# A change to a kernel

A Trainium2 kernel in Tile for eight cores. Each change is traced through the code before it is run; then its result is given, and at the end why.

## The inputs

From the reference program:

~~~python
D_MODEL = 1024
BATCH = 1
SEQ = 2048
DEPTH = 2
MEM_LEN = 256
MIX_W = D_MODEL
GROUP_W = MIX_W // 4
N_FOX_HEADS = 4
N_SB_HEADS = 4
N_MLA_HEADS = 4
N_MEM_HEADS = 4
HEAD_DIM = GROUP_W // 4
MLA_Q_RANK = 256
MLA_KV_RANK = 128
MLA_NOPE = HEAD_DIM
MLA_ROPE = 32
MLA_V = GROUP_W // N_MLA_HEADS
ROPE_THETA = 10000.0
BLOCK_Q = 128
LN_EPS = 1e-5
RMS_EPS = 1e-6
FOX_FORGET_BIAS_INIT = 3.0
DEEPNORM_ALPHA = (2 * DEPTH) ** 0.25
DEEPNORM_BETA = (8 * DEPTH) ** -0.25
SPLIT_SIZES = (GROUP_W, GROUP_W, GROUP_W, N_FOX_HEADS,
               GROUP_W, GROUP_W, GROUP_W,
               MLA_Q_RANK, MLA_KV_RANK, MLA_ROPE,
               GROUP_W,
               MIX_W)
IN_COLS = sum(SPLIT_SIZES)
kernel_name = 'hybrid_fox_stickbreak_mla_memory_deepnorm'
_drawn_inputs = setup_float32
def setup_float32(seed: int = 0) -> dict:
    key = jax.random.key(0)
    ks = jax.random.split(key, 18)
    f32 = jnp.float32
    nrm = lambda k, shape: jax.random.normal(k, shape, f32)
    return {
        'x': nrm(ks[0], (BATCH, SEQ, D_MODEL)),
        'mem': nrm(ks[1], (BATCH, MEM_LEN, D_MODEL)),
        'ln_in_g': 1.0 + 0.02 * nrm(ks[2], (D_MODEL,)),
        'ln_in_b': 0.02 * nrm(ks[3], (D_MODEL,)),
        'mem_ln_g': 1.0 + 0.02 * nrm(ks[4], (D_MODEL,)),
        'mem_ln_b': 0.02 * nrm(ks[5], (D_MODEL,)),
        'w_in': nrm(ks[6], (DEPTH, D_MODEL, IN_COLS)) * D_MODEL ** -0.5,
        'b_forget': FOX_FORGET_BIAS_INIT + 0.1 * nrm(ks[7], (DEPTH, N_FOX_HEADS)),
        'mla_q_norm_g': 1.0 + 0.02 * nrm(ks[8], (DEPTH, MLA_Q_RANK)),
        'w_mla_q_up': nrm(ks[9], (DEPTH, MLA_Q_RANK, N_MLA_HEADS * (MLA_NOPE + MLA_ROPE))) * MLA_Q_RANK ** -0.5,
        'mla_kv_norm_g': 1.0 + 0.02 * nrm(ks[10], (DEPTH, MLA_KV_RANK)),
        'w_mla_kv_up': nrm(ks[11], (DEPTH, MLA_KV_RANK, N_MLA_HEADS * (MLA_NOPE + MLA_V))) * MLA_KV_RANK ** -0.5,
        'w_mem_kv': nrm(ks[12], (DEPTH, D_MODEL, 2 * GROUP_W)) * D_MODEL ** -0.5,
        'w_out': nrm(ks[13], (DEPTH, MIX_W, D_MODEL)) * (MIX_W ** -0.5 * DEEPNORM_BETA),
        'ln_g': 1.0 + 0.02 * nrm(ks[14], (DEPTH, D_MODEL)),
        'ln_b': 0.02 * nrm(ks[15], (DEPTH, D_MODEL)),
    }
def setup_float32(seed=0):
    import zlib
    import numpy as np
    out = dict(_drawn_inputs(seed))
    spreads = {}
    factors = {'mem': 3.798,
     'ln_in_g': 2.77,
     'ln_in_b': 2.906,
     'mem_ln_g': 8.0,
     'mem_ln_b': 8.0,
     'b_forget': 64.0,
     'mla_q_norm_g': 8.0,
     'w_mla_q_up': 3.846,
     'mla_kv_norm_g': 8.0,
     'w_mla_kv_up': 3.198,
     'w_mem_kv': 3.494}
    for name, (base, spread) in spreads.items():
        noise = np.random.default_rng([zlib.crc32(name.encode()), seed]).standard_normal(out[name].shape)
        drawn = base * np.exp(spread * noise) if base else spread * noise
        out[name] = __import__('jax').numpy.asarray(drawn.astype(out[name].dtype))
    for name, factor in factors.items():
        out[name] = (out[name] * factor).astype(out[name].dtype)
    return out
def setup_inputs():
    return {k: jnp.asarray(v).astype(jnp.bfloat16) for k, v in setup_float32(0).items()}
~~~

## The kernel

This version passes the check below. Parts that the changes do not touch are left out, as marked.

~~~python
import numpy as np
from concourse import bass, mybir
from concourse.replica_groups import get_cc_xor_peer_info
F32 = mybir.dt.float32
F16 = mybir.dt.float16
I32 = mybir.dt.int32
BF = mybir.dt.bfloat16
AF = mybir.ActivationFunctionType
ALU = mybir.AluOpType
AX = mybir.AxisListType
GROUPS = [list(range(8))]
NEG = -1.0e30
ALPHA = 4 ** 0.25
MLA_SCALE = 96 ** -0.5
LCOLS = dict(fq=0, fk=256, fv=512, sq=772, sk=1028, sv=1284, cq=1540, ckv=1796, kr=1924, mq=1956, gate=2212)
def input_shard_spec():
    return {}
def _tables():
    p = np.arange(128)
    R, m = p // 16, p % 16
    key = 8 * m + R
    tneg = np.where(key[:, None] >= key[None, :], -1.0, 0.0).astype(np.float16)
    tri = np.where(key[:, None] <= key[None, :], 1.0, 0.0).astype(np.float32)
    mq = np.arange(128)
    m2 = np.zeros((8, 128, 8, 128), np.float32)
    mt = np.zeros((8, 3, 128, 2, 32), np.float32)
    for c in range(8):
        vis = (8 * np.arange(128)[None, None, :] + np.arange(8)[None, :, None]) <= (8 * mq[:, None, None] + c)
        m2[c] = np.where(vis, 0.0, NEG)
# ... lines 30 to 48 left out
    m2 = m2.reshape(8, 128, 8, 8, 16).transpose(0, 1, 2, 4, 3)
    return tneg, tri, m2.reshape(8, 128, 1024).astype(bf), mt.reshape(8, 3, 128, 64).astype(bf), cs
def kernel(tc, ins, outs):
# ... lines 52 to 55 left out
    d_tneg = nc.inline_tensor(tneg_np, name="c_tneg")
    d_tri = nc.inline_tensor(tri_np, name="c_tri")
    d_m2 = nc.inline_tensor(m2_np, name="c_mtwo")
    d_mt = nc.inline_tensor(mt_np, name="c_mt")
    d_cs = nc.inline_tensor(cs_np, name="c_cs")
    eye = np.eye(128, dtype=np.float32)
    d_i32 = nc.inline_tensor(eye, name="c_eyef")
    d_i16 = nc.inline_tensor(eye.astype(np.float16), name="c_eyeh")
    d_ibf = nc.inline_tensor(eye.astype(ml_dtypes.bfloat16), name="c_eyeb")
    pid = nc.partition_id()
    from contextlib import ExitStack, nullcontext
    with ExitStack() as es:
        cp = es.enter_context(tc.sbuf_pool(name="consts", bufs=1))
        wp = es.enter_context(tc.sbuf_pool(name="weights", bufs=8))
        pp = es.enter_context(tc.sbuf_pool(name="persist", bufs=1))
        tp = es.enter_context(tc.sbuf_pool(name="temps", bufs=2))
        big = es.enter_context(tc.psum_pool(name="big", bufs=2))
        psp = es.enter_context(tc.psum_pool(name="psp", bufs=4))
        def ps_tile(dt=F32, n=512):
            return psp.tile([128, n], dt, tag="ps", name="ps")
        def big_tile():
            return big.tile([128, 1024], F32, tag="big", name="bigt")
        i32 = cp.tile([128, 128], F32, name="i32")
        i16 = cp.tile([128, 128], F16, name="i16")
        ibf = cp.tile([128, 128], BF, name="ibf")
        tneg = cp.tile([128, 128], F16, name="tneg")
        nones = cp.tile([128, 128], F16, name="nones")
        tri = cp.tile([128, 128], F32, name="tri")
        ones32 = cp.tile([128, 128], F32, name="ones32")
        m2 = cp.tile([128, 1024], BF, name="m2")
        mt = cp.tile([128, 3, 64], BF, name="mt")
        cosr = cp.tile([128, 256], F32, name="cosr")
        sinr = cp.tile([128, 256], F32, name="sinr")
        powe = cp.tile([128, 2], F32, name="powe")
        ones16c = cp.tile([128, 16], F32, name="ones16c")
# ... lines 91 to 94 left out
        xt = tp.tile([128, 2, 1024], BF, tag="fourA", name="xt", bufs=1)
        memx = tp.tile([32, 1024], BF, tag="QL", name="memx", bufs=1)
        xv = ins["x"].rearrange("b (m c) d -> b c m d", c=8)
        for b in range(2):
            nc.sync.dma_start(out=xt[:, b, :], in_=xv[0, bass.ds(pid, 1), b * 128:(b + 1) * 128, :].rearrange("o p d -> (o p) d"))
        nc.scalar.dma_start(out=i32[:], in_=d_i32[:, :])
        gv = cp.tile([64, 128], BF, name="gv")
        gw = cp.tile([16, 128], BF, name="gw")
        gv32 = cp.tile([64, 128], F32, name="gv32")
        gT = cp.tile([128, 80], F32, name="gT")
        vecs = [("mem_ln_g", None, 8), ("mem_ln_b", None, 8), ("ln_g", 0, 8), ("ln_b", 0, 8),
# ... lines 106 to 111 stand in the diff
        nc.scalar.activation(out=warm[:], in_=warm[:], func=AF.Exp)
# ... lines 113 to 121 stand in the diff
        gq, gkv = cols[4:6], cols[6:8]
        nc.vector.memset(powe[:], -0.5)
# ... lines 124 to 142 stand in the diff
        VF, VM = VX[:, 0], VX[:, 1]
        VS = pp.tile([128, 16, 256], F16, name="VS")
        QF = pp.tile([128, 4, 256], F16, name="QF")
        QM = pp.tile([128, 4, 256], F16, name="QM")
        QE = pp.tile([128, 4, 256], F16, name="QE")
        QS = pp.tile([128, 4, 256], F16, name="QS")
        KEs = [pp.tile([128, 4, 8, 32], F16, name="KE")] * 2
        KEL = pp.tile([128, 4, 8, 32], F16, name="KEL")
        VEs = [pp.tile([128, 2, 260], F16, name="VE")] * 2
        Vm = [pp.tile([128, 2, n], F16, name="Vm" + s) for s, n in (("f", 260), ("s", 256), ("m", 260))]
        spg = pp.tile([128, 16, 4], F32, name="spg")
        VEm = [pp.tile([32, 260], F16, name="VEm%d" % i) for i in range(2)]
        NPT = 2
        PTs = [pp.tile([128, 3072], F16, name="PT%d" % i) for i in range(NPT)]
        pt_i = [0]
        KFf = KF[:].rearrange("p h r m -> p h (r m)")
        KSf = KS[:].rearrange("p h r m -> p h (r m)")
        def next_pt():
# ... lines 161 to 171 stand in the diff
            return ap.rearrange("p (h e) -> p h e", e=64)
        def pt_pair(PT, j):
            if j < 4:
                return PT[:, 0:2048].rearrange("p (t w) -> p t w", t=8)[:, 2 * j:2 * j + 2, 32 * j:256]
            return PT[:, 2048:3072].rearrange("p (t w) -> p t w", t=8)[:, 2 * j - 8:2 * j - 6, 32 * j - 128:128]
        def pt_blk(PT, t, b):
            if t < 8:
                return PT[:, t * 256 + b * 128:t * 256 + b * 128 + 128]
            return PT[:, 2048 + (t - 8) * 128:2048 + (t - 7) * 128]
        for l in range(2):
# ... lines 182 to 191 stand in the diff
            for i in range(2):
                nc.sync.dma_start(out=QF[65 + i:66 + i].rearrange("o h m -> o (h m)"), in_=d_row[:, 0:1024])
        def wslot(l, c0, n, eng=None):
            t = wp.tile([128, 2080], BF, tag="w", name="w")
            v = t[:, 0:8 * n].rearrange("p (k n) -> p k n", k=8)
            (eng or nc.sync).dma_start(out=v, in_=ins["w_in"][l, :, c0:c0 + n].rearrange("(k p) c -> p k c", p=128))
            return v
        def rsqrt(x, n):
# ... lines 200 to 203 left out
            nc.vector.tensor_scalar(out=yi, in0=yi, scalar1=-1, scalar2=0x5F375A86, op0=ALU.mult, op1=ALU.add)
            xh = tp.tile([128, 2], F32, name="xh")
            nc.vector.tensor_scalar(out=xh[:, 0:n], in0=x, scalar1=-0.5, scalar2=None, op0=ALU.mult)
            for _ in range(2):
                if n == 1:
                    nc.vector.scalar_tensor_tensor(out=t[:, 0:1], in0=y[:, 0:1], scalar=y[:, 0:1], in1=xh[:, 0:1], op0=ALU.mult, op1=ALU.mult)
                else:
                    nc.vector.tensor_tensor(out=t[:, 0:n], in0=y[:, 0:n], in1=y[:, 0:n], op=ALU.mult)
# ... lines 212 to 218 stand in the diff
                nc.vector.bn_stats(out=st[0:P, i, :], in_=src[:, i * 512:(i + 1) * 512])
            nc.vector.bn_aggr(out=mv[0:P, :], in_=st[0:P])
            if not pool:
                nc.vector.tensor_scalar(out=mv[:, 1:2], in0=mv[:, 1:2], scalar1=eps, scalar2=None, op0=ALU.add)
                return mv, rsqrt(mv[:, 1:2], 1), None
            rs = tp.tile([128, 1], F32, name="rs")
            nc.gpsimd.tensor_scalar(out=rs[0:P], in0=mv[0:P, 1:2], scalar1=eps, scalar2=None, op0=ALU.add)
# ... lines 226 to 232 stand in the diff
                for b in range(2):
                    nc.tensor.transpose(out=ps[:, b * 128:(b + 1) * 128], in_=n[:, b, kt * 128:(kt + 1) * 128], identity=i32[:])
                tmp = n[:, :, kt * 128:(kt + 1) * 128]
                hk = hi[:, kt, :].rearrange("p (b m) -> p b m", b=2)
# ... lines 237 to 239 left out
                (nc.gpsimd if kt % 3 == 1 else nc.vector).tensor_tensor(out=lk, in0=tmp, in1=hk, op=ALU.subtract)
        def transpose_mid(n, b, hi, g, bb):
            c = slice(128 * b, 128 * b + 128)
            for k4 in range(2):
                ps = ps_tile()
                for i in range(4):
                    kt = 4 * k4 + i
                    nc.tensor.transpose(out=ps[:, i * 128:(i + 1) * 128], in_=n[:, kt * 128:(kt + 1) * 128], identity=i32[:])
                for i in range(4):
                    kt = 4 * k4 + i
                    if b == 0 or i % 2:
                        nc.vector.tensor_scalar(out=hi[:, kt, c], in0=ps[:, i * 128:(i + 1) * 128], scalar1=g[:, kt:kt + 1], scalar2=bb[:, kt:kt + 1], op0=ALU.mult, op1=ALU.add)
                    else:
                        nc.scalar.activation(out=hi[:, kt, c], in_=ps[:, i * 128:(i + 1) * 128], func=AF.Identity, bias=bb[:, kt:kt + 1], scale=g[:, kt:kt + 1])
        def projT(ps_ap, wv, c0, hs):
            n = 8 * len(hs)
            i = 0
            for hT in hs:
                for kt in range(8):
                    nc.tensor.matmul(ps_ap, lhsT=wv[:, kt, c0:c0 + 128], rhs=hT[:, kt, :], start=(i == 0), stop=(i == n - 1))
                    i += 1
# ... lines 261 to 271 left out
        def split_heads(ps, hi, lo, hp, scale, perm=False):
            for e in range(2):
                h = 2 * hp + e
                if perm:
                    nc.scalar.mul(out=aperm(hi[0:64, h, :]), in_=tperm(ps[64 * e:64 * e + 64, 0:256]), mul=scale)
                else:
                    nc.scalar.mul(out=hi[0:64, h, :], in_=ps[64 * e:64 * e + 64, 0:256], mul=scale)
            if lo is not None:
                hu = tp.tile([128, 256], F16, name="hu", bufs=1)
                nc.scalar.mul(out=hu[:], in_=ps[:, 0:256], mul=scale)
                lu = tp.tile([128, 256], F16, name="lu", bufs=1)
                nc.vector.scalar_tensor_tensor(out=lu[:], in0=ps[:, 0:256], scalar=scale, in1=hu[:], op0=ALU.mult, op1=ALU.subtract)
                for e in range(2):
                    nc.vector.tensor_copy(out=lo[0:64, 2 * hp + e, :], in_=lu[64 * e:64 * e + 64, :])
# ... lines 286 to 313 left out
        def st_pairs(h, terms, msk, PT, extra=None, packed=None):
            for js in JG:
# ... lines 316 to 318 left out
                for j in js:
                    W = 256 - 32 * j
                    for i in range(2):
                        t = 2 * j + i
                        dst = ps[:, offs[t] - base:offs[t] - base + W]
# ... lines 324 to 328 left out
                for q, j in enumerate(js):
                    W = 256 - 32 * j
# ... lines 331 to 375 left out
        def pv_sb(h, P, half):
            e, kt = h % 2, 2 + h // 2
            ps = ps_tile()
            nt = 8 * (half + 1)
            for t in range(nt):
                W = sbw(half, t // 2)
                nc.tensor.matmul(ps[:, 128 - W:128], lhsT=VS[:, t, 128 * (h // 2):128 * (h // 2) + 128], rhs=P[:, offB[half, t]:offB[half, t] + W],
# ... lines 383 to 385 left out
            nc.vector.scalar_tensor_tensor(out=mixT[N, kt, c], in0=ps[N, 0:128], scalar=0.5 / ALPHA, in1=sg[N, h // 2, c], op0=ALU.mult, op1=ALU.mult)
        n0 = tp.tile([128, 2, 1024], F32, tag="U", name="n0", bufs=1)
        hT = pp.tile([128, 8, 256], F16, name="hT")
        hTl = tp.tile([128, 8, 256], F16, tag="hl", name="hTl", bufs=1)
        with tc.manual_schedule(engines={mybir.EngineType.Pool, mybir.EngineType.DVE}):
# ... lines 391 to 407 stand in the diff
                for i, c in enumerate(sq):
                    nc.tensor.matmul(pq[:, b:b + 1], lhsT=c[:, b * 128:(b + 1) * 128], rhs=ones32[:, 0:1], start=(i == 0), stop=(i == len(sq) - 1))
            rq = tp.tile([128, 2], F32, name="rq")
            nc.vector.tensor_scalar(out=rq[:], in0=pq[:, 0:2], scalar1=1.0 / n, scalar2=1e-6, op0=ALU.mult, op1=ALU.add)
            rq = rsqrt(rq[:], 2)
# ... lines 413 to 421 stand in the diff
            if l == 0:
# ... lines 423 to 429 stand in the diff
            for kt in range(8):
                nc.tensor.transpose(out=ps[:, kt * 32:(kt + 1) * 32], in_=mn[:, 0, kt * 128:(kt + 1) * 128], identity=i32[0:32, 0:32])
            tmp = tp.tile([128, 256], F32, tag="csq", name="mtmp", bufs=1)
            for kt in range(8):
                nc.vector.tensor_scalar(out=tmp[:, kt * 32:(kt + 1) * 32], in0=ps[:, kt * 32:(kt + 1) * 32], scalar1=gmem[:, kt:kt + 1], scalar2=bmem[:, kt:kt + 1], op0=ALU.mult, op1=ALU.add)
            nc.scalar.copy(out=mT[:, 0].rearrange("p k m -> p (k m)"), in_=tmp[:])
            nc.vector.tensor_tensor(out=mT[:, 1].rearrange("p k m -> p (k m)"), in0=tmp[:], in1=mT[:, 0].rearrange("p k m -> p (k m)"), op=ALU.subtract)
            def part(l):
                wmk = wp.tile([128, 2080], BF, tag="w", name="w")[:, 0:2048].rearrange("p (k n) -> p k n", k=8)
                wmv = wp.tile([128, 2080], BF, tag="w", name="w")[:, 0:2048].rearrange("p (k n) -> p k n", k=8)
                with tc.issue_after(frows[0].ins) if l == 1 else nullcontext():
                    nc.sync.dma_start(out=wmk, in_=ins["w_mem_kv"][l, :, 0:256].rearrange("(k p) c -> p k c", p=128))
                    nc.sync.dma_start(out=wmv, in_=ins["w_mem_kv"][l, :, 256:512].rearrange("(k p) c -> p k c", p=128))
                nn = 2 if l == 0 else 1
                for cg in range(2):
                    ps = ps_tile()
                    for i in range(nn):
                        for kt in range(8):
                            nc.tensor.matmul(ps[:, 0:32], lhsT=wmk[:, kt, cg * 128:(cg + 1) * 128], rhs=mT[:, i, kt, :], start=(i == 0 and kt == 0), stop=(i == nn - 1 and kt == 7))
                    for e in range(2):
                        src = ps[64 * e:64 * e + 64, 0:32].rearrange("p (k a) -> p a k", k=2)
                        hi = KEm[0:64, l, 2 * cg + e, :].rearrange("p (a k) -> p a k", k=2)
                        nc.scalar.copy(out=hi, in_=src)
                        if l == 0:
                            nc.vector.tensor_tensor(out=KEmL[0:64, 2 * cg + e, :].rearrange("p (a k) -> p a k", k=2), in0=src, in1=hi, op=ALU.subtract)
                ps = ps_tile()
                for kt in range(8):
                    nc.tensor.matmul(ps[0:32, 0:256], lhsT=mT[:, 0, kt, :], rhs=wmv[:, kt, :], start=(kt == 0), stop=(kt == 7))
                nc.vector.tensor_copy(out=vheads(VEm[l][:]), in_=vsrc(ps[0:32, 0:256]))
            return part
# ... lines 460 to 462 left out
        class Front:
            def __init__(self, l):
# ... lines 465 to 477 left out
                self.KSm = tp.tile([128, 2, 256], F16, name="KSm", bufs=1)
# ... lines 479 to 488 left out
            def pairT(self, w, b):
                ps = ps_tile()
                for hp in range(2):
                    for kt in range(8):
                        nc.tensor.matmul(ps[:, hp * 128:(hp + 1) * 128], lhsT=w[:, kt, hp * 128:(hp + 1) * 128], rhs=hT[:, kt, b * 128:(b + 1) * 128], start=(kt == 0), stop=(kt == 7))
                return ps[:, 0:256].rearrange("p (g t a) -> p g a t", g=2, a=16)
            def kf(self, b):
                ps = self.pairT(self.wKF, b)
                dst = self.KFm[:].rearrange("p (g e) (a t) -> p g e a t", e=2, t=16)
                for e in range(2):
                    nc.scalar.copy(out=dst[0:64, :, e, :, 8 * b:8 * b + 8], in_=ps[64 * e:64 * e + 64])
            def ks(self, b):
                ps = self.pairT(self.wKS, b)
                nc.scalar.copy(out=self.KSm[:].rearrange("p g (a t) -> p g a t", t=16)[:, :, :, 8 * b:8 * b + 8], in_=ps)
            def ckv(self, b):
                n = 8 * len(self.hs)
                for c in range(2):
                    for i in range(n):
                        nc.tensor.matmul(self.bt[:, 512 * c + 128 * b:512 * c + 128 * b + 128], lhsT=self.wckv[:, i % 8, c * 128:(c + 1) * 128],
                                         rhs=self.hs[i // 8][:, i % 8, b * 128:(b + 1) * 128], start=(i == 0), stop=(i == n - 1))
        for l in range(2):
            split = l == 0
            KE, VE = KEs[l][:].rearrange("p h r m -> p h (r m)"), VEs[l]
            hs = [hT, hTl] if split else [hT]
            hi_only = [hT]
# ... lines 514 to 520 stand in the diff
            def wearly(i, c0, n=256):
                if l == 0 or i < 0:
                    v = wp.tile([128, 2080], BF, tag="w", name="w")[:, 0:2048].rearrange("p (k n) -> p k n", k=8)
                else:
                    v = U[:, 8192 + 2048 * i:10240 + 2048 * i].bitcast(BF).rearrange("p (k n) -> p k n", k=8)
                if c0 is not None:
                    nc.sync.dma_start(out=v, in_=ins["w_in"][l, :, c0:c0 + 256].rearrange("(k p) c -> p k c", p=128))
                return v
            wkvu = tp.tile([128, 512], BF, name="wkvu", bufs=1)
            nc.sync.dma_start(out=wkvu[:], in_=ins["w_mla_kv_up"][l])
            wqu = tp.tile([128, 2, 512], BF, name="wqu", bufs=1)
            with tc.issue_after(pw0.ins):
                nc.gpsimd.memset(wqu[:, :, 384:512], 0.0)
            nc.sync.dma_start(out=wqu[:, :, 0:384], in_=ins["w_mla_q_up"][l].rearrange("(k p) c -> p k c", p=128))
            wqr = tp.tile([128, 2, 2, 128], BF, name="wqr", bufs=1)
            with tc.issue_after(pw0.ins):
                for s in range(2):
                    for k in range(2):
                        dst = wqr[:, s, k, :].rearrange("p (h e) -> p h e", h=4)
                        src = wqu[:, k, 0:384].rearrange("p (h e) -> p h e", h=4)
                        if s == 0:
                            nc.gpsimd.tensor_copy(out=dst, in_=src[:, :, 64:96])
# ... lines 543 to 554 stand in the diff
            KML = U[:, 8192:16384].rearrange("p (h r m) -> p h r m", h=4, r=8)
            KMf = U[:, 0:8192].rearrange("p (h f) -> p h f", h=4)
            KMLf = U[:, 8192:16384].rearrange("p (h f) -> p h f", h=4)
            shared = [KF[0:64], KS[:], VF, VS[:], VM, spg[:], U[0:96, 0:16384 if split else 8192]]
            if l == 0:
                shared += [KEL[0:64]]
            shared += [KEs[l][0:64], VEs[l][:]]
            waits = []
            with tc.collective(replica_groups=GROUPS, shared_outs=shared, sems=5) as cc:
                def bcast(sem, dst, src, pat, acq, **kw):
                    inc = cc.remote_dma_broadcast_einops(dst, src, remote_sem=cc.sems[sem], repeat=pat, **kw)
                    waits.append((sem, inc, acq))
# ... lines 567 to 574 left out
                def bcast_v(sem, Vall, Vmine, acq):
                    for b in range(2):
                        bcast(sem, Vall[:, 8 * b:8 * b + 8, :], Vmine[:, b, :], "R (t m) f -> S (R m) t f", acq, sizes=dict(m=16))
                if l == 1:
                    mem_send(1, bcast, 4)
                sp, KFm, KSm, bt = front.sp, front.KFm, front.KSm, front.bt
                pck = bt[:, 0:256]
                for b in range(l, 2):
                    front.vf(b, False)
                nc.vector.tensor_tensor(out=sp[:], in0=sp[:], in1=bfor[:, l, :].unsqueeze(1).to_broadcast([128, 2, 4]), op=ALU.add)
                nc.scalar.activation(out=sp[:], in_=sp[:], func=AF.Softplus, scale=-1.0)
                for b in range(2):
                    bcast(0, spg[:, 8 * b:8 * b + 8, :], sp[:, b, :], "R (t m) f -> S (R m) t f", spg[:], sizes=dict(m=16))
                for b in range(l, 2):
                    front.kf(b)
                bcast(1, KF[0:64], KFm[0:64], "R p h f -> S p h R f", KF[0:64])
                bcast_v(1, VF, Vm[0], VF)
                for b in range(l, 2):
                    front.ckv(b)
                cs = tp.tile([128, 256], F32, tag="th", name="cskv", bufs=1)
                nc.scalar.square(out=cs[:], in_=pck)
                KMm = tp.tile([128, 2, 4, 256], F16, tag="KMm", name="KMm", bufs=1)
                r1 = tp.tile([128, 256], F32, tag="r1", name="r1", bufs=1)
                r2 = tp.tile([128, 256], F32, tag="csq", name="r2", bufs=1)
                nc.vector.tensor_tensor(out=r1[64:96, :], in0=bt[64:96, 512:768], in1=cosr[64:96, :], op=ALU.mult)
                nc.vector.tensor_tensor(out=r2[64:96, :], in0=bt[96:128, 512:768], in1=sinr[96:128, :], op=ALU.mult)
                nc.vector.tensor_tensor(out=r1[64:96, :], in0=r1[64:96, :], in1=r2[64:96, :], op=ALU.add)
                for h in range(4):
                    nc.scalar.copy(out=aperm(KMm[64:96, 0, h, :]), in_=tperm(r1[64:96, :]))
                if split:
                    for h in range(4):
                        nc.vector.tensor_tensor(out=aperm(KMm[64:96, 1, h, :]), in0=tperm(r1[64:96, :]), in1=aperm(KMm[64:96, 0, h, :]), op=ALU.subtract)
                for b in range(l, 2):
                    front.ks(b)
                for b in range(2):
# ... lines 610 to 617 stand in the diff
                nc.tensor.matmul(psF[:, 0:64].rearrange("p (h t) -> p h t", h=4), lhsT=tri[:], rhs=sv, start=True, stop=True)
                psF2 = ps_tile()
                nc.tensor.matmul(psF2[:, 0:64].rearrange("p (h t) -> p h t", h=4), lhsT=ones32[:], rhs=sv, start=True, stop=True)
                Fi = tp.tile([128, 64], F32, name="Fi")
                for h in range(4):
                    nc.vector.tensor_tensor_scan(out=Fi[:, h * 16:(h + 1) * 16], data0=ones16c[:], data1=psF2[:, h * 16:(h + 1) * 16], initial=0.0, op0=ALU.mult, op1=ALU.add)
                Ft = tp.tile([128, 64], F32, name="Ft")
                nc.vector.tensor_tensor(out=Ft[:], in0=Fi[:], in1=psF2[:, 0:64], op=ALU.subtract)
                nc.vector.tensor_tensor(out=Ft[:], in0=Ft[:], in1=psF[:, 0:64], op=ALU.add)
                Fh = tp.tile([128, 2, 64], F16, name="Fh")
                nc.vector.tensor_scalar(out=Fh[:, 0, :], in0=Ft[:], scalar1=1.0 / 64, scalar2=None, op0=ALU.mult)
                nc.vector.scalar_tensor_tensor(out=Fh[:, 1, :], in0=Ft[:], scalar=1.0 / 64, in1=Fh[:, 0, :], op0=ALU.mult, op1=ALU.subtract)
                with nc.allow_non_contiguous_dma(reason="forget rows"):
                    for i in range(2):
# ... lines 632 to 640 stand in the diff
                    nc.vector.tensor_tensor(out=ckh[:, 1, :], in0=cn[:], in1=ckh[:, 0, :], op=ALU.subtract)
                for h in range(4):
                    ps = ps_tile()
                    for i in range(ns):
                        nc.tensor.matmul(ps[:, 0:256], lhsT=wkvu[:, h * 128:(h + 1) * 128], rhs=ckh[:, i, :], start=(i == 0), stop=(i == ns - 1))
                    nc.scalar.copy(out=aperm(KMm[0:64, 0, h, :]), in_=tperm(ps[0:64, 0:256]))
                    if split:
                        nc.vector.tensor_tensor(out=aperm(KMm[0:64, 1, h, :]), in0=tperm(ps[0:64, 0:256]), in1=aperm(KMm[0:64, 0, h, :]), op=ALU.subtract)
                wv_ap = wkvu[:].rearrange("p (h e) -> p h e", h=4)[:, :, 64:128]
                for b in range(2):
                    ps = ps_tile()
                    for i in range(ns):
                        nc.tensor.matmul(ps[:, 0:256].rearrange("p (h e) -> p h e", h=4), lhsT=ckh[:, i, b * 128:(b + 1) * 128], rhs=wv_ap, start=(i == 0), stop=(i == ns - 1))
                    nc.vector.tensor_copy(out=vheads(Vm[2][:, b, :]), in_=vsrc(ps[:, 0:256]))
                bcast(2, KM[0:96], KMm[0:96, 0], "R p h f -> S p h R f", U[0:96, 0:8192])
# ... lines 656 to 666 stand in the diff
                nc.sync.dma_start(out=U[96:128, 0:8192], in_=d_kmr[:, :])
# ... lines 668 to 688 stand in the diff
                for hp in range(2):
                    ps = ps_tile()
                    projT(ps[:, 0:256], wQS, hp * 128, hi_only)
                    for e in range(2):
                        nc.scalar.mul(out=QS[64 * e:64 * e + 64, 2 * hp + e, :], in_=ps[64 * e:64 * e + 64, 0:256], mul=0.125)
            def rms_cq():
# ... lines 695 to 701 stand in the diff
            QML = tp.tile([128, 4, 256], F16, tag="QL2", name="QML", bufs=1)
            if split:
                nc.vector.memset(QML[96:128], 0.0)
            def qup(ps_ap, wap):
                i = 0
                for s in range(ns):
                    for k in range(2):
                        nc.tensor.matmul(ps_ap, lhsT=wap(k), rhs=cqh[:, s, k, :], start=(i == 0), stop=(i == 2 * ns - 1))
                        i += 1
            def qup_nope():
                for h in range(4):
                    ps = ps_tile()
                    qup(ps[:, 0:256], lambda k: wqu[:, k, h * 96:h * 96 + 128])
                    nc.scalar.mul(out=QM[0:64, h, :], in_=ps[0:64, 0:256], mul=MLA_SCALE)
                    if split:
                        nc.vector.scalar_tensor_tensor(out=QML[0:64, h, :], in0=ps[0:64, 0:256], scalar=MLA_SCALE, in1=QM[0:64, h, :], op0=ALU.mult, op1=ALU.subtract)
            def qup_rope():
                psu = ps_tile()
                qup(psu[:, 0:256], lambda k: wqr[:, 0, k, :])
                pss = ps_tile()
# ... lines 722 to 724 left out
                nc.vector.scalar_tensor_tensor(out=r1[:], in0=psu[:, 0:256], scalar=MLA_SCALE, in1=cosr[:], op0=ALU.mult, op1=ALU.mult)
                nc.vector.scalar_tensor_tensor(out=r2[:], in0=pss[:, 0:256], scalar=MLA_SCALE, in1=sinr[:], op0=ALU.mult, op1=ALU.mult)
# ... lines 727 to 762 left out
            def mem_head(h):
                ps = ps_tile()
                for kt in range(2):
                    tm = [(KE, QE)]
                    if split:
                        tm += [(KE, QEL), (KEL[:].rearrange("p h r m -> p h (r m)"), QE)]
# ... lines 769 to 772 left out
                def pv():
                    po = ps_tile()
# ... lines 775 to 777 left out
                    gate_out(po, 3, h, mix, sgs[3])
                return pv
            jobs = []
            for h in range(4):
                jobs.append((0, h, QF, KFf, 67, 64, [(lambda t, h=h: KFf[:, h, t::16], QF[:, h, :])], VF))
            for h in range(4):
                tm = [(lambda t, h=h: KMf[:, h, t::16], QM[:, h, :])]
                if split:
                    tm.append((lambda t, h=h: KMf[:, h, t::16], QML[:, h, :]))
                    tm.append((lambda t, h=h: KMLf[0:96, h, t::16], QM[0:96, h, :]))
                jobs.append((2, h, QM, KMf, 96, 96, tm, VM))
            def start(job):
                mx = tp.tile([128, 2], F32, name="mx")
# ... lines 791 to 797 stand in the diff
            if l == 0:
                proj_mq()
                qup_nope()
                qup_rope()
# ... lines 802 to 804 left out
            for n, (typ, h, Q, K, rows, rp, tm, V) in enumerate(jobs):
# ... lines 806 to 812 left out
                if n >= 4:
                    put_row(mxe[:, :, n - 4], QE, n - 4, 64)
                PT = next_pt()
# ... lines 816 to 846 left out
            SA = U2[:].rearrange("p (s h f) -> p s h f", s=2, h=4)
# ... lines 848 to 853 left out
            for half in range(2):
                last = 8 * half + 7
                done = last
                for js in reversed(SBG[0]) if half == 0 else SBG[1]:
# ... lines 858 to 871 left out
                    for t in range(done - 1, max(2 * js[0] - 2, -1), -1):
                        done = t
                        W, W1 = sbw(half, t // 2), sbw(half, (t + 1) // 2)
                        dst = SA[:, 1, :, offB[half, t] + W - W1:offB[half, t] + W]
# ... lines 876 to 880 left out
            def sb_second(h, half):
                last = 8 * half + 7
                for js in SBG[half]:
# ... lines 884 to 887 left out
                    for j in js:
                        W = sbw(half, j)
                        for t in (2 * j, 2 * j + 1):
                            r = slice(offB[half, t], offB[half, t] + W)
                            dst = ps[:, r.start - base:r.stop - base]
# ... lines 893 to 897 left out
                    for j in js:
                        if (half == 0) == (j < 4):
                            W = sbw(half, j)
# ... lines 901 to 928 left out
            def finish(b):
# ... lines 930 to 939 left out
                mv, rs, _ = stats(bt, eps=1e-5 / (ALPHA * ALPHA), pool=False)
                if l == 0:
                    normalize(bt[:], n32[b][:], mv, rs)
                else:
                    nc.vector.scalar_tensor_tensor(out=t1[:], in0=bt[:], scalar=mv[:, 0:1], in1=gB[:, 0, :], op0=ALU.subtract, op1=ALU.mult)
                    acq = KF[:] if b == 0 else VX[:]
                    if b == 0:
                        tail.append(tail_es.enter_context(tc.collective(replica_groups=GROUPS, shared_outs=[KF[:], VX[:]], sems=3)))
# ... lines 948 to 951 left out
                    for arm in tc.SwitchCoreId([POOL, SP], n=256):
# ... lines 953 to 960 left out
                        else:
                            to = get_cc_xor_peer_info(arm.logical, r, node_id_4=arm.node_id_4)
                            for sm, c in parts:
                                cc.remote_dma(slots[b][:, r, c], ob[:, b, c], remote_sem=cc.sems[sm], pid=to.peer_pid, routing_id=to.peer_routing_id,
# ... lines 965 to 987 left out
~~~

## The check

Each version is built for the chip and then run in the instruction-level simulator with its race detector on. The run must end, and the outputs must be finite and agree with the reference within bounds. A version can fail by a data race, a semaphore race, a deadlock, NaN or inf, wrong values, a read of memory that it has not written, or a refusal by the build. The simulator fills memory that was never written with NaN and refuses most reads of bytes that still belong to an earlier tile. Tile gives a tile its slot at its first write; tiles of one tag take their slots in the order in which the code first writes them, while other ready work may be reordered; a deadlock over slots is found when the kernel is built. The race detector takes semaphore waits and drains, with what follows from them, as order. Queue order serves between TensorE's matmuls and transposes, except in the row-tile case below; on another engine it does not order a compute instruction's write after an earlier compute instruction's read, whatever the distance. It also counts as data races, when nothing orders them, two engines on one PSUM bank and 32-partition quadrant, reads included; two matmuls from different row tiles of one tiling mode into one bank and quadrant; and two Pool instructions in which different Q7 cores both read or both write the same 16 partitions, the cores being counted from each operand's start partition. A wait on an engine's compute instruction covers its earlier compute instructions. Most reads of SBUF or PSUM bytes last written under another tensor's name are refused, padding included.

## Change 1, to the kernel above

~~~diff
--- before.py
+++ after.py
@@ -106,6 +106,8 @@
                 ("mla_q_norm_g", 0, 2), ("mla_q_norm_g", 1, 2), ("mla_kv_norm_g", 0, 1), ("mla_kv_norm_g", 1, 1)]
         warm = cp.tile([128, 1], F32, name="warm")
         nc.vector.memset(warm[:], 0.0)
+        zc = cp.tile([128, 1], F16, name="zc")
+        nc.vector.memset(zc[:], 0.0)
         nc.vector.memset(gv[:], 0.0)
         nc.scalar.dma_start(out=gw[0:8, :], in_=ins["ln_in_g"].rearrange("(k p) -> k p", p=128))
         nc.scalar.dma_start(out=gw[8:16, :], in_=ins["ln_in_b"].rearrange("(k p) -> k p", p=128))
@@ -113,9 +115,7 @@
         gin, bin_ = gT[:, 64:72], gT[:, 72:80]
         cols = []
         at = 0
-        for nm, l, n in vecs:
-            src = ins[nm] if l is None else ins[nm][l]
-            nc.scalar.dma_start(out=gv[at:at + n, :], in_=src.rearrange("(k p) -> k p", p=128))
+        for _, _, n in vecs:
             cols.append(gT[:, at:at + n])
             at += n
         gmem, bmem, g1, b1 = cols[0:4]
@@ -124,19 +124,31 @@
         nc.vector.memset(ones32[:], 1.0)
         nc.vector.memset(nones[:], -1.0)
         nc.vector.memset(ones16c[:], 1.0)
-        memv = ins["mem"][0].rearrange("(k r i) d -> r k i d", k=2, r=8)
-        for k in range(2):
-            nc.sync.dma_start(out=memx[16 * k:16 * k + 16, :], in_=memv[bass.ds(pid, 1), k, :, :].rearrange("o i d -> (o i) d"))
         bfor = cp.tile([128, 2, 4], BF, name="bfor")
-        for l in range(2):
-            nc.scalar.dma_start(out=bfor[:, l, :], in_=ins["b_forget"][l:l + 1, :].to_broadcast([128, 4]))
-        def late_consts():
-            nc.scalar.dma_start(out=cosr[:], in_=d_cs[bass.ds(pid, 1), 0, :, :].rearrange("o p d -> (o p) d"))
-            nc.scalar.dma_start(out=sinr[:], in_=d_cs[bass.ds(pid, 1), 1, :, :].rearrange("o p d -> (o p) d"))
-            for dst, src in ((i16, d_i16), (ibf, d_ibf), (tneg, d_tneg), (tri, d_tri)):
-                nc.scalar.dma_start(out=dst[:], in_=src[:, :])
-            nc.scalar.dma_start(out=m2[:], in_=d_m2[bass.ds(pid, 1), :, :].rearrange("o p d -> (o p) d"))
-            nc.scalar.dma_start(out=mt[:], in_=d_mt[bass.ds(pid, 1), :, :, :].rearrange("o s p d -> (o p) s d"))
+        def small_loads():
+            at = 0
+            for nm, l, n in vecs:
+                src = ins[nm] if l is None else ins[nm][l]
+                nc.sync.dma_start(out=gv[at:at + n, :], in_=src.rearrange("(k p) -> k p", p=128))
+                at += n
+            memv = ins["mem"][0].rearrange("(k r i) d -> r k i d", k=2, r=8)
+            for k in range(2):
+                nc.sync.dma_start(out=memx[16 * k:16 * k + 16, :], in_=memv[bass.ds(pid, 1), k, :, :].rearrange("o i d -> (o i) d"))
+            for l in range(2):
+                nc.sync.dma_start(out=bfor[:, l, :], in_=ins["b_forget"][l:l + 1, :].to_broadcast([128, 4]))
+            nc.vector.tensor_copy(out=gv32[:], in_=gv[:])
+            psg = ps_tile()
+            nc.tensor.transpose(out=psg[:, 0:64], in_=gv32[:], identity=i32[0:64, 0:64])
+            nc.vector.tensor_copy(out=gT[:, 0:64], in_=psg[:, 0:64])
+        def consts_a():
+            nc.sync.dma_start(out=cosr[:], in_=d_cs[bass.ds(pid, 1), 0, :, :].rearrange("o p d -> (o p) d"))
+            nc.sync.dma_start(out=sinr[:], in_=d_cs[bass.ds(pid, 1), 1, :, :].rearrange("o p d -> (o p) d"))
+            nc.sync.dma_start(out=tri[:], in_=d_tri[:, :])
+        def consts_b():
+            for dst, src in ((i16, d_i16), (ibf, d_ibf), (tneg, d_tneg)):
+                nc.sync.dma_start(out=dst[:], in_=src[:, :])
+            nc.sync.dma_start(out=m2[:], in_=d_m2[bass.ds(pid, 1), :, :].rearrange("o p d -> (o p) d"))
+            nc.sync.dma_start(out=mt[:], in_=d_mt[bass.ds(pid, 1), :, :, :].rearrange("o s p d -> (o p) s d"))
         KF = pp.tile([128, 4, 8, 256], F16, name="KF")
         KS = pp.tile([128, 2, 8, 256], F16, name="KS")
         VX = pp.tile([128, 2, 16, 260], F16, name="VX")
@@ -161,11 +173,6 @@
             t = PTs[pt_i[0] % NPT]
             pt_i[0] += 1
             return t
-        def late_memsets():
-            with tc.issue_after(pw0.ins):
-                nc.gpsimd.memset(QS[:], 0.0)
-                for i in range(NPT):
-                    nc.gpsimd.memset(PTs[i][:], 0.0)
         def vheads(ap):
             return ap.rearrange("p (h e) -> p h e", e=65)[:, :, 0:64]
         def vsrc(ap):
@@ -182,10 +189,16 @@
             nc.vector.memset(VEm[l][:].rearrange("p (h e) -> p h e", e=65)[:, :, 64:65], 2.0)
         for v in (Vm[0], Vm[2]):
             nc.vector.memset(v[:].rearrange("p b (h e) -> p b h e", e=65)[:, :, :, 64:65], 2.0)
-        def pad_rows():
+        nc.scalar.copy(out=KFf[64:128].rearrange("p h f -> p (h f)"), in_=zc[64:128, 0:1].to_broadcast([64, 8192]))
+        for t in (QF, QE, KEL):
+            nc.vector.memset(t[64:128], 0.0)
+        nc.vector.memset(QM[96:128], 0.0)
+        nc.gpsimd.memset(KEs[0][64:128], 0.0)
+        nc.gpsimd.memset(QS[:], 0.0)
+        nc.gpsimd.memset(PTs[0][:], 0.0)
+        def const_rows():
             with tc.issue_after(pw0.ins):
-                for t in (KF, KEs[0], QF, QE, KEL):
-                    nc.gpsimd.memset(t[64:128], 0.0)
+                nc.gpsimd.memset(PTs[1][:], 0.0)
             nc.sync.dma_start(out=KF[64:65].rearrange("o h r m -> o (h r m)"), in_=d_row[:, :])
             for KE in KEs[0:1]:
                 nc.sync.dma_start(out=KE[64:65].rearrange("o h r m -> o (h r m)"), in_=d_row[:, 0:1024])
@@ -212,7 +225,7 @@
                     nc.vector.tensor_tensor(out=t[:, 0:n], in0=t[:, 0:n], in1=xh[:, 0:n], op=ALU.mult)
                 nc.vector.scalar_tensor_tensor(out=y[:, 0:n], in0=t[:, 0:n], scalar=1.5, in1=y[:, 0:n], op0=ALU.add, op1=ALU.mult)
             return y
-        def stats(src, P=128, eps=1e-5, pool=True):
+        def stats(src, P=128, eps=1e-5, pool=True, after=None):
             st = tp.tile([128, 2, 6], F32, name="st")
             mv = tp.tile([128, 2], F32, name="mv", bufs=4)
             for i in range(2):
@@ -226,7 +239,7 @@
             pw = nc.gpsimd.tensor_tensor(out=rs[0:P], in0=rs[0:P], in1=powe[0:P, 0:1], op=ALU.pow)
             return mv, rs, pw
         def normalize(src, dst, mv, rs, P=128):
-            nc.vector.tensor_scalar(out=dst, in0=src, scalar1=mv[0:P, 0:1], scalar2=rs[0:P, 0:1], op0=ALU.subtract, op1=ALU.mult)
+            return nc.vector.tensor_scalar(out=dst, in0=src, scalar1=mv[0:P, 0:1], scalar2=rs[0:P, 0:1], op0=ALU.subtract, op1=ALU.mult)
         def transpose_in(n, hi, lo, g, bb):
             for kt in range(8):
                 ps = ps_tile()
@@ -391,17 +404,12 @@
             mvs = [stats(xt[:, b, :]) for b in range(2)]
             pw0 = mvs[1][2]
             for b in range(2):
-                normalize(xt[:, b, :], n0[:, b, :], mvs[b][0], mvs[b][1])
+                nrm = normalize(xt[:, b, :], n0[:, b, :], mvs[b][0], mvs[b][1])
             nc.vector.tensor_copy(out=gv32[0:16, :], in_=gw[:])
             psg = ps_tile()
             nc.tensor.transpose(out=psg[:, 0:16], in_=gv32[0:16, :], identity=i32[0:16, 0:16])
             nc.vector.tensor_copy(out=gT[:, 64:80], in_=psg[:, 0:16])
         transpose_in(n0, hT, hTl, gin, bin_)
-        nc.vector.tensor_copy(out=gv32[:], in_=gv[:])
-        psg = ps_tile()
-        nc.tensor.transpose(out=psg[:, 0:64], in_=gv32[:], identity=i32[0:64, 0:64])
-        nc.vector.tensor_copy(out=gT[:, 0:64], in_=psg[:, 0:64])
-        late_consts()
         def rms_bc(sq, n):
             pq = ps_tile()
             for b in range(2):
@@ -413,9 +421,7 @@
             pr = ps_tile()
             for b in range(2):
                 nc.tensor.matmul(pr[:, b * 128:(b + 1) * 128], lhsT=rq[:, b:b + 1].to_broadcast([128, 128]), rhs=i32[:], start=True, stop=True)
-            rr = tp.tile([128, 256], F32, name="rr", bufs=1)
-            nc.scalar.copy(out=rr[:], in_=pr[:, 0:256])
-            return rr
+            return pr
         def mem_send(l, bcast, sem):
             bcast(sem, KEs[l][0:64], KEm[0:64, l], "R p h f -> S p h R f", KEs[l][0:64])
             bcast(sem, VEs[l][:], VEm[l][:], "R (k m) f -> S (R m) k f", VEs[l][:], sizes=dict(m=16))
@@ -423,7 +429,8 @@
                 bcast(sem, KEL[0:64], KEmL[0:64], "R p h f -> S p h R f", KEL[0:64])
         def mem_kv():
             mn = tp.tile([32, 1, 1024], F32, tag="mix", name="mn", bufs=1)
-            mv, rs, _ = stats(memx[:], P=32)
+            with tc.issue_after(nrm.ins):
+                mv, rs, _ = stats(memx[:], P=32, after=pw0)
             normalize(memx[:], mn[:, 0, :], mv, rs, P=32)
             mT = tp.tile([128, 2, 8, 32], F16, name="mT", bufs=1)
             ps = ps_tile()
@@ -514,7 +521,7 @@
             ns = 2 if split else 1
             if l == 0:
                 front = Front(0)
-                pad_rows()
+                small_loads()
             U = None
             if l == 1:
                 U = tp.tile([128, 18432], F16, tag="U", name="U", bufs=1)
@@ -543,12 +550,17 @@
                         else:
                             nc.gpsimd.tensor_copy(out=dst[:, :, 0:16], in_=src[:, :, 80:96])
                             nc.gpsimd.tensor_copy(out=dst[:, :, 16:32], in_=src[:, :, 64:80])
+            if l == 0:
+                consts_a()
             wVS = wearly(0, LCOLS["sv"])
             if l == 0:
                 U = tp.tile([128, 18432], F16, tag="U", name="U", bufs=1)
-            wMQ = wearly(1, LCOLS["mq"])
             wQF = wearly(2, LCOLS["fq"])
             wCQ = wearly(3, LCOLS["cq"])
+            wMQ = wearly(1, LCOLS["mq"])
+            if l == 0:
+                const_rows()
+                consts_b()
             if l == 1:
                 wQS = wearly(4, LCOLS["sq"])
             KM = U[:, 0:8192].rearrange("p (h r m) -> p h r m", h=4, r=8)
@@ -610,8 +622,6 @@
                     ps = ps_tile()
                     projR(ps[:, 0:256], wVS, 256, hi_only, b)
                     nc.vector.tensor_copy(out=Vm[1][:, b, :], in_=ps[:, 0:256])
-                bcast(3, KS[:], KSm[:], "R p h f -> S p h R f", KS[:])
-                bcast_v(3, VS, Vm[1], VS[:])
                 arrive(0)
                 psF = ps_tile()
                 sv = spg[:].rearrange("p t h -> p h t")
@@ -632,9 +642,28 @@
                         for h in range(4):
                             frow = nc.sync.dma_start(out=KFf[65 + i:66 + i, h, :].rearrange("o (p t) -> o p t", t=16), in_=Fh[:, i, h * 16:(h + 1) * 16])
                 arrive(*((4, 1) if l == 1 else (1,)))
+                if l == 0:
+                    mem_part = mem_kv()
+                else:
+                    nc.vector.memset(QM[96:97], 0.0)
+                    nc.vector.memset(QE[64:65, :, :], 0.0)
+                    nc.vector.memset(QF[64:65, :, :], 0.0)
+                for hp in range(2):
+                    ps = ps_tile()
+                    projT(ps[:, 0:256], wQF, hp * 128, hi_only)
+                    split_heads(ps, QF, None, hp, 0.125)
+                cs2 = tp.tile([128, 4, 256], F32, tag="mix", name="cs2", bufs=1)
+                cqh = tp.tile([128, 2, 2, 256], F16, name="cqh", bufs=1)
+                def proj_cq():
+                    ps = ps_tile()
+                    for k in range(2):
+                        projT(ps[:, k * 256:(k + 1) * 256], wCQ, k * 128, hs)
+                    nc.scalar.square(out=cs2[:, 0:2, :], in_=ps[:].rearrange("p (k q) -> p k q", k=2))
+                    nc.scalar.copy(out=cs2[:, 2:4, :], in_=ps[:].rearrange("p (k q) -> p k q", k=2))
+                proj_cq()
                 rr = rms_bc([cs], 128)
                 cn = tp.tile([128, 256], F32, tag="r1", name="cn", bufs=1)
-                nc.vector.scalar_tensor_tensor(out=cn[:], in0=pck, scalar=gkv[l][:, 0:1], in1=rr[:], op0=ALU.mult, op1=ALU.mult)
+                nc.vector.scalar_tensor_tensor(out=cn[:], in0=pck, scalar=gkv[l][:, 0:1], in1=rr[:, 0:256], op0=ALU.mult, op1=ALU.mult)
                 ckh = tp.tile([128, 2, 256], F16, name="ckh", bufs=1)
                 nc.scalar.copy(out=ckh[:, 0, :], in_=cn[:])
                 if split:
@@ -656,11 +685,11 @@
                 if split:
                     bcast(2, KML[0:96], KMm[0:96, 1], "R p h f -> S p h R f", U[0:96, 8192:16384])
                 bcast_v(2, VM, Vm[2], VM)
+                bcast(3, KS[:], KSm[:], "R p h f -> S p h R f", KS[:])
+                bcast_v(3, VS, Vm[1], VS[:])
                 if l == 0:
-                    mem_part = mem_kv()
                     mem_part(0)
                     mem_send(0, bcast, 4)
-                    late_memsets()
                 arrive(*((2, 3) if l == 1 else (2, 3, 4)))
             frows.append(frow)
             with tc.issue_after(frow.ins):
@@ -668,21 +697,6 @@
             QEL = tp.tile([128, 4, 256], F16, tag="QL", name="QEL", bufs=1)
             if split:
                 nc.vector.memset(QEL[64:128], 0.0)
-            nc.vector.memset(QM[96:128], 0.0)
-            nc.vector.memset(QE[64:65, :, :], 0.0)
-            nc.vector.memset(QF[64:65, :, :], 0.0)
-            for hp in range(2):
-                ps = ps_tile()
-                projT(ps[:, 0:256], wQF, hp * 128, hi_only)
-                split_heads(ps, QF, None, hp, 0.125)
-            cs2 = tp.tile([128, 4, 256], F32, tag="mix", name="cs2", bufs=1)
-            cqh = tp.tile([128, 2, 2, 256], F16, name="cqh", bufs=1)
-            def proj_cq():
-                ps = ps_tile()
-                for k in range(2):
-                    projT(ps[:, k * 256:(k + 1) * 256], wCQ, k * 128, hs)
-                nc.scalar.square(out=cs2[:, 0:2, :], in_=ps[:].rearrange("p (k q) -> p k q", k=2))
-                nc.scalar.copy(out=cs2[:, 2:4, :], in_=ps[:].rearrange("p (k q) -> p k q", k=2))
             if l == 0:
                 wQS = wslot(l, LCOLS["sq"], 256)
             def proj_qs():
@@ -695,7 +709,7 @@
                 rr = rms_bc([cs2[:, k, :] for k in range(2)], 256)
                 for k in range(2):
                     cn = tp.tile([128, 256], F32, tag="r1", name="cn", bufs=1)
-                    nc.vector.scalar_tensor_tensor(out=cn[:], in0=cs2[:, 2 + k, :], scalar=gq[l][:, k:k + 1], in1=rr[:], op0=ALU.mult, op1=ALU.mult)
+                    nc.vector.scalar_tensor_tensor(out=cn[:], in0=cs2[:, 2 + k, :], scalar=gq[l][:, k:k + 1], in1=rr[:, 0:256], op0=ALU.mult, op1=ALU.mult)
                     nc.scalar.copy(out=cqh[:, 0, k, :], in_=cn[:])
                     if split:
                         nc.vector.tensor_tensor(out=cqh[:, 1, k, :], in0=cn[:], in1=cqh[:, 0, k, :], op=ALU.subtract)
@@ -791,7 +805,6 @@
                 return mx, max_causal(job[1], job[2], job[3], job[4], mx)
             sgs = {0: gate(0)}
             pend = []
-            proj_cq()
             proj_qs()
             rms_cq()
             mix = tp.tile([128, 2, 1024], F16, tag="mix", name="mix", bufs=1)
~~~

### Trace

1. Hunks, in order.
 - `zc`: a [128,1] F16 zero column.
 - The `gv`, `mem` and `b_forget` loads move into `small_loads`, on the SP queue. The `gv32` cast, its transpose and the `gT[:, 0:64]` copy go with them.
 - `late_consts` splits into `consts_a` (cosr, sinr, tri) and `consts_b` (i16, ibf, tneg, m2, mt).
 - `late_memsets` and `pad_rows` go. The zeroing of KF, QF, QE, KEL, QM, KE, QS and PT0 comes early on ACT, DVE and Pool; PT1 is zeroed in `const_rows`.
 - `stats` gains `after`; `normalize` returns its instruction.
 - `rms_bc` returns the PSUM tile `pr`, where it returned an SBUF copy `rr`.
 - `mem_kv` is issued after `nrm`.
 - `wMQ` moves behind `wCQ` in tag "w".
 - The sem-3 broadcasts move behind sem 2.
 - `mem_kv()`, the QF projection, `cs2`, `cqh` and `proj_cq` move into the collective, ahead of `rms_bc([cs], 128)`.
 - Both users of `rr` now read `rr[:, 0:256]`.

2. `gT[:, 0:64]`: are its columns filled before use? `cols` are only views. `small_loads` writes gv by DMA, casts it to gv32, transposes it with `i32[0:64, 0:64]` and copies to gT, just after `Front(0)`. `gmem` and `bmem` are first read in `mem_kv()`, inside the collective, and `gkv` after that. gv32[0:16] is read by the earlier transpose before the whole tile is rewritten; Tile tracks that write after read. The `memset(gv[:], 0.0)` remains for the rows without vectors. All writers precede the readers under the same names.

3. Constants: cosr, sinr and tri are loaded by `consts_a()` before the collective reads `cosr[64:96, :]` and `tri[:]`. `consts_b()` also runs before the collective; the printed uses of rope and forget need nothing from it. `rms_bc` and the memory transposes use i32, loaded at the top. bfor comes from `small_loads` and is first read at the `sp` add.

4. Pad rows: who zeroes what?
 - KF[64:128] is 4·8·256 = 8192 F16 per partition. The ACT copy reads `zc[64:128, 0:1].to_broadcast([64, 8192])`, the same 64 partitions and a step of 0, which is a legal read. Rows 64 to 66 are then overwritten by the `d_row` and frow DMAs.
 - QF, QE and KEL rows 64 to 127 are zeroed on DVE, with QF rows 65 and 66 set by the later DMA.
 - QM[96:128] is zeroed once. Layer 1 re-zeroes only rows 96, 64 and 64 of QM, QE and QF, the rows that the printed `put_row` (row 64 for QE) and the row fields 64 and 96 of the jobs name.
 - QS and PT0 are zeroed early; PT1 in `const_rows`, before the job loop.
 No printed read lacks a writer.

5. Pool memsets: KE[64:128] starts at partition 64 while QS and PT0 start at 0. Do different Q7 cores touch the same partitions? Counted from the start, KE's partitions 64 to 79 belong to core 0, and in QS to core 4. The three memsets write different tiles. The text of the check speaks of accesses to the same memory, and no byte is shared, so no conflicting pair of bytes is found. Later accesses to the bytes that a memset zeroes depend on it, and Tile issues those waits.

6. Tag "mix", bufs=1: mn is first written in `mem_kv()`, then cs2 in `proj_cq`, then the job-stage `mix`. mn's last reads are the eight transposes inside `mem_kv()`, which precede cs2's first write. cs2 is last read in `rms_cq`, called before `mix` is made. No cycle. Tag "csq": r2 is consumed by the rope add before mtmp. Tag "QL": memx is last read by `normalize`, before QEL. Tag "r1": r1's last read is the rope subtraction, then cn.

7. Tag "w", eight slots: in layer 0 the order VS, QF, CQ, MQ swaps only positions among tiles already present; QF and CQ now release earlier. `wmk` and `wmv` still come in `mem_part(0)`, after them. Front's own count stands in left-out lines, so no total is formed. In layer 1 the slices of U stay disjoint at 8192+2048·i for i = 0..4, ending at 18432.

8. Semaphores: `bcast(3, ...)` and `bcast_v(3, ...)` now come after the sem-2 sends. The earlier waits are `arrive(0)` and `arrive(1)` or `arrive(4, 1)`, none on 3. `arrive(2, 3)` or `arrive(2, 3, 4)` still follows both. The body of `arrive` is left out, but every send precedes its named wait. KSm and Vm[1] are untouched in between.

9. `after=pw0` has no use in the printed body of `stats`, so it is inert. `nrm.ins` mirrors `pw0.ins`: both are returned instruction objects, and `nrm` comes before `mem_kv` in issue order, so the DVE edge points backwards.

10. The PSUM operand: is it legal to drop the `rr` copy? `pr = ps_tile()` comes from `psp`, a PSUM pool. In `rms_cq`, `in0=cs2[:, 2 + k, :]` is SBUF and `in1=rr[:, 0:256]` is PSUM: one PSUM tensor, legal.
 In the collective, the instruction is `scalar_tensor_tensor(out=cn[:], in0=pck, scalar=gkv[l][:, 0:1], in1=rr[:, 0:256], ...)`. `pck = bt[:, 0:256]`, and `bt = front.bt` is the destination of `nc.tensor.matmul(self.bt[:, 512 * c + 128 * b:...` in `ckv`. TensorE writes only PSUM, so `bt` is PSUM. Both tensor inputs are therefore in PSUM, shapes [128,256] each. The gkv column is a pointer scalar and does not count.

11. The Trainium skill's PSUM page states that a VectorE instruction may take at most one tensor input from PSUM; given two, the chip reads the second as zeros without an error. Before the change `rr` was an SBUF copy by `nc.scalar.copy`, which kept the instruction legal. The other printed two-input DVE operations pair PSUM with SBUF: `in0=Fi[:], in1=psF2`, `in0=src, in1=hi`, `in0=ps, in1=hu`. So this is a new operand form.
 Consequence if it ran as on the chip: cn = pck·g·0 = 0, so ckh, the MLA keys' nope part and Vm[2] become zero, finite and far from the reference, in both layers.

12. Weighing: steps 2 to 9 close. The instruction of step 10 violates an operand rule on every schedule. It is met first when the instruction is built, if the build enforces the rule; otherwise it would yield wrong values, and a simulator that models neither would let it through. A refusal by the build is the expected first failure, with wrong values next.

Verdict before the run: the build refuses it (chance of passing: 23 in 100).

### Result

The version was refused by the build.

~~~text
AssertionError: scalar_tensor_tensor: in0 and in1 cannot both be in PSUM; an instruction reads at most one non-scalar input from PSUM (copy one to SBUF first)
~~~

## Trying a fix

Step 10 found it: in0 is pck, a view of PSUM tile bt, and in1 is rr[:, 0:256], now the PSUM tile pr. The repair stages pr through cn in SBUF, which needs no further tile; rms_cq already pairs cs2 in SBUF with pr and stays.

~~~diff
--- before.py
+++ after.py
@@ -664,5 +664,6 @@
                 rr = rms_bc([cs], 128)
                 cn = tp.tile([128, 256], F32, tag="r1", name="cn", bufs=1)
-                nc.vector.scalar_tensor_tensor(out=cn[:], in0=pck, scalar=gkv[l][:, 0:1], in1=rr[:, 0:256], op0=ALU.mult, op1=ALU.mult)
+                nc.scalar.copy(out=cn[:], in_=rr[:, 0:256])
+                nc.vector.scalar_tensor_tensor(out=cn[:], in0=pck, scalar=gkv[l][:, 0:1], in1=cn[:], op0=ALU.mult, op1=ALU.mult)
                 ckh = tp.tile([128, 2, 256], F16, name="ckh", bufs=1)
                 nc.scalar.copy(out=ckh[:, 0, :], in_=cn[:])
~~~

The instruction then has one PSUM input, pck, and multiplies cn in place over identical elements. The ACT copy waits for the last reader of tag r1, and Tile orders the DVE instruction after it. No SBUF or PSUM space is added. The remaining risk is a fault elsewhere in the large reordering that the refusal hid, such as the early Pool memsets with start partitions 64 and 0, or slots whose users stand in left-out lines. Chance of passing: 72 in 100.

The patched version passed the check.

The pass confirms that this pair was the fault and that one staged input cures it, with no second fault behind it that the check finds; the patched version was not run on a chip. The patch gives back one ACT copy of `rr[:, 0:256]` ahead of `cn`, so in the collective the direct read of `pr` is lost, while `rms_cq` keeps it. Staging `pck` just after `cs` is the other place, at the price of a further SBUF tile.

## Why change 1 failed

The rule that decides the case is in the message, and the Trainium skill's PSUM page states it too: at most one tensor input of a VectorE instruction from PSUM, pointer scalars not counted. Before the change `in0=pck` already stood there, protected by `nc.scalar.copy(out=rr[:], in_=pr[:, 0:256])` in `rms_bc`, which put the second input in SBUF.

On a chip. The build refuses this version, so no program exists and nothing reaches a chip.

The trace in hindsight. Step 10 decided it, and step 11 supplied the rule. The condition in step 12, "if the build enforces the rule", is settled: it does.

Step 6 is false in one clause for layer 1: "r1's last read is the rope subtraction" holds only under `split`. Without it the last reads are the copies into `KMm[64:96, 0, h, :]`; these also precede `cn`, so the conclusion stands.

Step 5 is false where it says that the check speaks of accesses to the same memory: for Pool pairs the check's wording names only "the same 16 partitions". The patched version keeps those memsets and passed; the printed text does not show what keeps the Pool pairs apart, so the argument from separate bytes is not what the pass bears out.

Steps 7 and 8 rested partly on left-out lines, as they said. The patched version keeps their orders of tag "w" and of the sends, and it passed.

Step 1 is false in one clause: `mem_kv()` already stood inside the collective, and the change only moves it ahead of `rms_bc([cs], 128)`.

Step 11 is too broad in two clauses. Some of the other printed two-input DVE operations read only SBUF, such as `in0=cn[:], in1=ckh[:, 0, :]`; none that is printed reads two PSUM tensors. In `Vm[2]` only the columns that `vheads` selects would become zero, since each head's last column keeps the 2.0 of its memset. Neither clause changes the verdict.

To carry over. When a helper that returned an SBUF copy is changed to return its PSUM tile, check every VectorE instruction that reads the result for another tensor input in PSUM, tracing views such as `pck` back to the tile that a matmul writes.
